# A change to a kernel

A Trainium2 kernel in Tile. Each change is traced through the code before it is run; then its result is given, and at the end why.

## The inputs

From the reference program:

~~~python
D_MODEL = 2048
BATCH = 1
SEQ = 128
DEPTH = 1
DEC_BATCH = 1
DEC_SEQ = 512
PAST_LEN = 128
GRID_W = 64
D_MIX = D_MODEL
D_A = D_MIX // 2
HEAD_A = 64
N_HEADS_A = D_A // HEAD_A
D_B = D_MIX - D_A
N_GROUPS_B = 8
HEAD_B = D_B // N_GROUPS_B
CHUNK = 128
DECAY_LORA = 64
A_LORA = 64
GATE_LORA = 160
C_SHIFT = 3 * D_A + DECAY_LORA + A_LORA + GATE_LORA
P_IN = C_SHIFT + 2 * D_B
D_FF = -(-8 * D_MODEL // (3 * 256)) * 256
RMS_EPS = 1e-6
GN_EPS = HEAD_A * 1e-5
LN_EPS = 1e-5
F32 = jnp.float32
kernel_name = 'hymba_rwkv7_gmlp_flow_step'
_drawn_inputs = setup_inputs
def setup_inputs(seed: int = 0) -> dict:
    key = jax.random.key(seed)
    ks = jax.random.split(key, 32)
    nrm = lambda k, shape, s: jax.random.normal(k, shape, F32) * s
    L = DEPTH
    return {
        'x_prompt': nrm(ks[0], (BATCH, SEQ, D_MODEL), 1.0),
        'x_sample': nrm(ks[1], (DEC_BATCH, DEC_SEQ, D_MODEL), 1.0),
        'state_rwkv': nrm(ks[2], (DEC_BATCH, DEPTH, 2, N_HEADS_A, HEAD_A, HEAD_A), 1.0),
        'c': nrm(ks[3], (DEC_BATCH, D_MODEL), 1.0),
        'c_ctx': nrm(ks[4], (D_MODEL,), 1.0),
        'w_mod': nrm(ks[5], (L, D_MODEL, 6 * D_MODEL), 0.5 * D_MODEL ** -0.5),
        'b_mod': nrm(ks[6], (L, 6 * D_MODEL), 0.02),
        'norm1_g': 1.0 + nrm(ks[7], (L, D_MODEL), 0.05),
        'w_in': nrm(ks[8], (L, D_MODEL, P_IN), D_MODEL ** -0.5),
        'mu_shift': jax.random.uniform(ks[9], (L, 4, C_SHIFT), F32, 0.0, 0.5),
        'w0': jax.random.uniform(ks[10], (L, 2, D_A), F32, -4.0, 1.0),
        'w2': nrm(ks[11], (L, 2, DECAY_LORA, D_A), 0.5 * DECAY_LORA ** -0.5),
        'a0': nrm(ks[12], (L, 2, D_A), 0.5),
        'a2': nrm(ks[13], (L, 2, A_LORA, D_A), 0.5 * A_LORA ** -0.5),
        'g2': nrm(ks[14], (L, GATE_LORA, D_A), GATE_LORA ** -0.5),
        'k_k': 0.85 + nrm(ks[15], (L, D_A), 0.05),
        'k_a': 1.0 + nrm(ks[16], (L, D_A), 0.05),
        'r_k': nrm(ks[17], (L, N_HEADS_A, HEAD_A), 0.1),
        'gn_w': 1.0 + nrm(ks[18], (L, N_HEADS_A, HEAD_A), 0.05),
        'gn_b': nrm(ks[19], (L, N_HEADS_A, HEAD_A), 0.02),
        'gmlp_ln_g': 1.0 + nrm(ks[20], (L, N_GROUPS_B, HEAD_B), 0.05),
        'gmlp_ln_b': nrm(ks[21], (L, N_GROUPS_B, HEAD_B), 0.02),
        'w_spatial': nrm(ks[22], (L, N_GROUPS_B, CHUNK, CHUNK), CHUNK ** -0.5),
        'b_spatial': 1.0 + nrm(ks[23], (L, N_GROUPS_B, CHUNK), 0.05),
        'w_out': nrm(ks[24], (L, D_MIX, D_MODEL), D_MIX ** -0.5),
        'norm2_g': 1.0 + nrm(ks[25], (L, D_MODEL), 0.05),
        'w_ffn_gate': nrm(ks[26], (L, D_MODEL, D_FF), D_MODEL ** -0.5),
        'w_ffn_up': nrm(ks[27], (L, D_MODEL, D_FF), D_MODEL ** -0.5),
        'w_ffn_down': nrm(ks[28], (L, D_FF, D_MODEL), D_FF ** -0.5),
        'final_norm_g': 1.0 + nrm(ks[29], (D_MODEL,), 0.05),
    }
def setup_inputs(seed=0):
    import zlib
    import numpy as np
    out = dict(_drawn_inputs(seed))
    spreads = {}
    factors = {'gn_w': 7.082,
     'gn_b': 21.765,
     'gmlp_ln_g': 7.976,
     'gmlp_ln_b': 31.368,
     'b_spatial': 7.773,
     'norm2_g': 4.023}
    for name, (base, spread) in spreads.items():
        noise = np.random.default_rng([zlib.crc32(name.encode()), seed]).standard_normal(out[name].shape)
        drawn = base * np.exp(spread * noise) if base else spread * noise
        out[name] = __import__('jax').numpy.asarray(drawn.astype(out[name].dtype))
    for name, factor in factors.items():
        out[name] = (out[name] * factor).astype(out[name].dtype)
    return out
~~~

## The kernel

This version passes the check below. Parts that the changes do not touch are left out, as marked.

~~~python
import itertools
import math
from contextlib import ExitStack
import concourse.bass as bass
import concourse.tile as tile
from concourse import mybir
from concourse.masks import make_identity
from concourse._compat import with_exitstack
F32 = mybir.dt.float32
F32R = mybir.dt.float32r
BF16 = mybir.dt.bfloat16
AF = mybir.ActivationFunctionType
# ... lines 13 to 16 left out
P = 128
D = 2048
KB = D // P
T = 640
NT = T // P
HALF = T // 2
CH = 64
NCH = T // CH
# ... lines 25 to 28 left out
DA = 1024
NPAIR = DA // P
# ... lines 31 to 36 left out
LEAD = 2
AMIN = 1.5
ADIV = 12.0
RAW = 4
SMIN = 3.0
GRAN = (1, 3)
SDIV = 9.0
# ... lines 44 to 50 stand in the diff
NREC = 8
CHK = (3, 3, 4, 4, 4, 4)
POOLK = (3,)
LAG = 4
LAST_LAG = 3
ROWO = 4
RAWB = 13
# ... lines 58 to 65 left out
C_MU = 0
# ... lines 67 to 78 left out
F_R, F_G, F_X, F_Z, F_T, REC = 0, 128, 256, 384, 512, 576
class Op:
# ... lines 81 to 83 left out
    def run_of(x):
        n = 1
        for step, count in reversed(list(x.ap)[1 if x.space != DRAM else 0:]):
            if step != n:
# ... lines 88 to 90 left out
    def __init__(self, eng, name, fn, args, kw):
# ... lines 92 to 94 left out
        rest = [x for k, x in [*enumerate(args), *kw.items()] if ap(x) and not any(x is y for y in outs)]
# ... lines 96 to 117 left out
class Kept:
    def __init__(self, pool, bufs=1):
        self.pool, self.bufs, self.past = pool, bufs, {}
    def tile(self, shape, dtype, name, tag=None, bufs=None):
        kw = dict(tag=tag) if tag else {}
        t = self.pool.tile(shape, dtype, name=name, **kw, **({"bufs": bufs} if bufs else {}))
        old = self.past.setdefault(tag or name, [])
        old.append(t.tensor.name)
        if len(old) > (bufs or self.bufs):
            PRED[t.tensor.name] = old[-1 - (bufs or self.bufs)]
        return t
# ... lines 129 to 135 left out
class Ring:
    def __init__(self, pool, tag, bufs):
        self.pool, self.tag, self.bufs, self.live = pool, tag, bufs, []
# ... lines 139 to 142 left out
    def tile(self, shape, dtype, name):
        assert self.free()
        t = self.pool.tile(shape, dtype, tag=self.tag, name=name, bufs=self.bufs)
        self.live.append([t, False])
        return t
    def done(self, t):
        for e in self.live:
            if e[0] is t:
                e[1] = True
class Slots:
# ... lines 153 to 158 left out
    def tile(self, shape, dtype, name):
        tag = self.idle.pop(0)
        t = self.pool.tile(shape, dtype, tag=tag, name=name)
        self.busy[id(t)] = tag, t
        return t
    def done(self, t):
        self.idle.append(self.busy.pop(id(t))[0])
def queue(q):
    while True:
        yield lambda: bool(q)
        yield from q.pop(0)
class Task:
    def __init__(self, gen, prio):
        self.gen, self.prio, self.item, self.over = gen, prio, None, False
        self.step()
    def step(self):
        try:
            self.item = next(self.gen)
            if isinstance(self.item, Op):
                self.item = [self.item]
        except StopIteration:
            self.item, self.over = None, True
    def rank(self):
        return self.prio() if callable(self.prio) else self.prio
class Lister:
    HAND, DRAIN, LAND, RATE = 0.15, 0.2, 1.3, 280e3
    def __init__(self, wide):
        self.clock = dict.fromkeys(("PE", "DVE", "ACT", "POOL", "SP", "DMA"), 0.0)
        self.written, self.used, self.tasks, self.tiling = {}, {}, [], (P, P)
        self.wide = Task(wide, 0)
        self.tasks.append(self.wide)
# ... lines 190 to 209 left out
    def emit(self, task):
        for o in task.item:
# ... lines 212 to 221 left out
            done = end + self.DRAIN * (o.eng == "PE")
            for n in o.writes:
                self.written[n] = (done, by)
            for n in o.reads | o.writes:
                self.used.setdefault(n, {})[by] = done
        task.step()
    def pick(self, eng, tasks):
        now = self.clock[eng]
        c = [(self.ready(t.item), t.rank(), i, t) for i, t in enumerate(tasks)]
        if eng == "PE":
            small = [x for x in c if x[3] is not self.wide and x[0] + SLACK * (x[3].item[0].tiling != self.tiling or self.tiling == (P, P)) <= now]
            wide = [x for x in c if x[3] is self.wide and x[0] <= now]
# ... lines 234 to 239 left out
            if small and (not wide or len(small) >= TOGETHER or now - min(small)[0] >= PATIENCE):
                return now, min(small)[3]
            if wide:
                return now, self.wide
        start = min(max(now, x[0]) for x in c)
        return start, min((x for x in c if max(now, x[0]) <= start), key=lambda x: (x[1], x[0], x[2]))[3]
    def run(self, last=False):
        while not self.wide.over or last:
            for t in self.tasks:
                while callable(t.item) and t.item():
                    t.step()
# ... lines 251 to 254 left out
            if not by:
                assert last
# ... lines 257 to 259 left out
def flow_step(ctx: ExitStack, tc, x_prompt, x_sample, state_rwkv, c, c_ctx, w_mod, b_mod,
# ... lines 261 to 264 left out
    V, S, G, TE = nc.vector, nc.scalar, nc.gpsimd, nc.tensor
# ... lines 266 to 273 left out
    cp = ctx.enter_context(tc.tile_pool(name="const", bufs=1))
    dp = ctx.enter_context(tc.tile_pool(name="dram", bufs=1, space=DRAM))
    cbx = ExitStack()
    cb = cbx.enter_context(tc.tile_pool(name="constb", bufs=1))
# ... lines 278 to 280 left out
    for h in range(2):
        s = slice(CH * h, CH * h + CH)
# ... lines 283 to 286 left out
    V.tensor_tensor_scan(out=mask[:, CH:P], data0=ones16, data1=I2, initial=0.0,
                         op0=ALU.mult, op1=ALU.add)
# ... lines 289 to 295 left out
    def bcast(col, like):
        for _ in like.shape[2:]:
            col = col.unsqueeze(2)
        return col.to_broadcast(list(like.shape))
# ... lines 300 to 302 left out
    modc = {g: cp.tile([P, KB, 2], F32, name=f"modc{g}") for g in (2, 3, 4, 5)}
    cT = cb.tile([P, 2 * KB + 32], F32, name="cT")
    d_o = dp.tile([KB, P, T], F32, name="d_o")
    d_x1 = dp.tile([KB, P, T], F32, name="d_x1")
# ... lines 307 to 313 left out
    st = ctx.enter_context(tc.tile_pool(name="st", bufs=3, side="right"))
    def split(src, nk):
        n = 512 // nk
        raw = st.tile([P, nk, n], F32, tag="raw", name="raw", bufs=3)
        hi = st.tile([P, nk, n], F32R, tag="hi", name="hi")
        lo = st.tile([P, nk, n], F32R, tag="lo", name="lo")
        nc.sync.dma_start(raw, src.rearrange("(k p) n -> p k n", p=P))
        S.copy(hi, raw)
        V.tensor_sub(lo, raw, hi.bitcast(F32))
        return hi, lo
    def mod_cols(pspool, ms, out, tag="pt"):
        pt = pspool.tile([P, 4, P], F32, tag=tag, name="ptm")
        for cb in range(4):
            TE.transpose(pt[:, cb, :], ms[:, cb * P:(cb + 1) * P], ident)
        src = pt.rearrange("p cb (j r) -> p j cb r", r=32)
        for v in range(2):
# ... lines 330 to 345 stand in the diff
                mybir.DependencyClass.NoSync, mybir.DependencyReason.DATA), reason="chain")
    hp = ExitStack()
    hpool = hp.enter_context(tc.tile_pool(name="hpool", bufs=1))
    junk = hpool.tile([P, D], F32, tag="h_hi", name="junk")
    xall = hpool.tile([P, NT, D], F32, tag="h_lo", name="xall")
# ... lines 351 to 357 stand in the diff
        p0b = ph.enter_context(tc.tile_pool(name="p0b", bufs=2))
        wmp = ph.enter_context(tc.tile_pool(name="wmp", bufs=5))
        psx = ExitStack()
        ps0 = psx.enter_context(tc.tile_pool(name="ps0", bufs=6, space=PSUM))
        for t in range(NT):
            nc.sync.dma_start(xall[:, t, :], xrows(t))
# ... lines 364 to 372 left out
        S.activation(th0, crow, AF.Tanh, scale=0.5)
        V.tensor_scalar(th0, th0, 0.5, 0.5, op0=ALU.mult, op1=ALU.add)
        V.tensor_mul(crow, crow, th0)
        pc = ps0.tile([P, 4, P], F32, tag="pt", name="pc")
        TE.transpose(pc[:, 0, 0:32], crow, ident[0:32, 0:32])
        G.memset(cT, 0.0)
        cT3 = cT[:, 0:2 * KB].rearrange("p (k v) -> p k v", v=2)
        V.tensor_copy(cT3[:, :, 0], pc[:, 0, 0:16])
        V.tensor_copy(cT3[:, :, 1], pc[:, 0, 16:32])
        xnT = p0.tile([P, KB, T], F32, name="xnT")
        for t in range(NT):
            xt = xall[:, t, :]
            ss = p0b.tile([P, 1], F32, name="ss")
            S.activation(junk, xt, AF.Square, accum_out=ss)
# ... lines 387 to 390 left out
            for q in range(4):
                pt = ps0.tile([P, 4, P], F32, tag="pt", name="ptx")
                for b in range(4):
                    TE.transpose(pt[:, b, :], xt[:, (4 * q + b) * P:(4 * q + b + 1) * P], ident)
                (S.copy if q % 2 else V.tensor_copy)(xnT[:, 4 * q:4 * q + 4, t * P:(t + 1) * P], pt)
        pp = ps0.tile([P, 4, P], F32, tag="pt", name="pp")
        TE.transpose(pp[:, 0, 0:48], rowC, ident[0:48, 0:48])
        bmod = p0.tile([P, 2, KB], F32, name="bmod")
# ... lines 399 to 422 left out
        def params():
            pp = ptE.tile([P, 4, P], F32, tag="ptE", name="pp")
            TE.transpose(pp[:, 0, :], rowA, ident)
            TE.transpose(pp[:, 1, :], rowB, ident)
            V.tensor_copy(prm[:, 0:nA], pp[:, 0, 0:nA])
            V.tensor_copy(prm[:, nA:C_N1], pp[:, 1, 0:C_N1 - nA])
            V.tensor_copy(prm[:, C_N2:NPRM], pp[:, 1, C_N2 - nA:NPRM - nA])
        psx.close()
# ... lines 431 to 437 stand in the diff
            pm = pm_.tile([P, 512], F32, tag="pmod", name=f"pm{g}")
            V.memset(pm, 0.0)
            for q in range(4):
                wt = wmp.tile([P, 4, 512], F32, tag="wmod", name="wt")
                nc.sync.dma_start(wt, w_mod[0, 512 * q:512 * q + 512, g * D + 512 * j:g * D + 512 * j + 512]
                                  .rearrange("(i p) n -> p i n", p=P))
                for i in range(4):
                    k = 2 * (4 * q + i)
                    TE.matmul(pm[32 * i:32 * i + 2, :], cT[:, k:k + 2], wt[:, i, :],
# ... lines 447 to 449 left out
            S.copy(ms, pm)
            yield
            pt = ptE.tile([P, 4, P], F32, tag="ptE", name="ptm")
            for cb in range(4):
                TE.transpose(pt[:, cb, :], ms[:, cb * P:(cb + 1) * P], ident)
            m = mc[:, g, 4 * j:4 * j + 4, :]
            V.tensor_reduce(out=m, in_=pt.rearrange("p cb (i r) -> p cb r i", r=32)[:, :, 0:2, :],
                            axis=AX.X, op=ALU.add)
            V.tensor_tensor(out=m, in0=m, in1=bc(bmod[:, g, 4 * j:4 * j + 4]), op=ALU.add)
# ... lines 459 to 473 stand in the diff
            for kb in range(4 * j, 4 * j + 4):
                hf = p0b.tile([P, T], F32, name="hf")
                for (lo, hi, v) in SEG:
                    V.tensor_scalar(hf[:, lo:hi], xnT[:, kb, lo:hi], mc[:, 1, kb, v:v + 1],
                                    mc[:, 0, kb, v:v + 1], op0=ALU.mult, op1=ALU.add)
                S.copy(h_hi[:, kb, :], hf)
                V.tensor_sub(h_lo[:, kb, :], hf, h_hi[:, kb, :].bitcast(F32))
            prods = products(j)
            if j == 1:
                rows()
            if j == 2:
                params()
# ... lines 486 to 492 stand in the diff
    osl = lambda h: slice(64 * (1 - h), 64 * (1 - h) + 64)
    lo32 = lambda h: slice(64 * (1 - h), 64 * (1 - h) + 32)
    hi32 = lambda h: slice(64 * (1 - h) + 32, 64 * (1 - h) + 64)
    scan1 = bk.tile([P, HALF], BF16, name="scan1", bufs=1)
    V.memset(scan1, 1.0)
    V.memset(scan1.rearrange("p (c t) -> p c t", t=CH)[:, :, 0:1], 0.0)
    waM = bk.tile([P, 2, T], F32R, name="waM", bufs=1)
    c0l = bk.tile([P, 27], F32, name="c0l", bufs=1)
    c0c = bk.tile([P, 27], F32, name="c0c", bufs=1)
    def mucol(m, b):
        col = C_MU + 24 * m + b if b < 24 else (C_MU2 + 2 * m + b - 24 if b < 26 else C_MU3 + m)
        return prm[:, col:col + 1]
    for (dst, a, n) in ((slice(0, 24), C_MU, 24), (slice(24, 26), C_MU2, 2), (slice(26, 27), C_MU3, 1)):
        V.tensor_add(c0c[:, dst], prm[:, a:a + n], prm[:, a + n:a + 2 * n])
        V.tensor_add(c0l[:, dst], prm[:, a + 2 * n:a + 3 * n], prm[:, a + 3 * n:a + 4 * n])
# ... lines 508 to 510 left out
    w0h = bk.tile([P, 32], F32, name="w0h", bufs=1)
    V.tensor_scalar_mul(w0h, prm[:, C_W0:C_W0 + 32], 0.5)
    kah = bk.tile([P, 8], F32, name="kah", bufs=1)
    V.tensor_scalar_mul(kah, prm[:, C_KA:C_KA + 8], 0.5)
    ka1 = bk.tile([P, 8], F32, name="ka1", bufs=1)
# ... lines 516 to 519 left out
    class Mixer:
        def __init__(self):
            self.q, self.left, self.budget, self.done, self.apart = [], 0.0, 0.0, 0, False
# ... lines 523 to 526 left out
        def run(self, budget, many=True):
            if self.apart and not many or wide[0] < self.hold:
# ... lines 529 to 531 left out
            while self.budget > 0 and self.q:
                try:
                    c = next(self.q[0])
                    if isinstance(c, int):
                        self.hold, self.budget = wide[0] + c, 0.0
# ... lines 537 to 542 left out
                except StopIteration:
                    self.q.pop(0)
                    self.done += 1
# ... lines 546 to 550 left out
                self.run(1e9)
            self.left = self.budget = 0.0
        def finish(self, i):
            self.until(lambda: self.done > i)
        def until(self, ready):
            while self.q and not ready():
# ... lines 557 to 563 stand in the diff
            yield oS.activation(dst[:, lo:hi], pr[:, lo:hi], AF.Copy, scale=(c0c if v else c0l)[:n, b:b + 1])
        def add(o, i, m):
            return oV.scalar_tensor_tensor(out=o, in0=i, scalar=mucol(m, b)[:n, :], in1=o, op0=ALU.mult, op1=ALU.add)
        d3, q3 = v3(dst), v3(pr)
        yield add(d3[:, :, 1:CH], q3[:, :, 0:CH - 1], 0)
        yield add(d3[:, :, 0:CH - 1], q3[:, :, 1:CH], 1)
        yield add(dst[:, 576:577], pr[:, 575:576], 0)
        yield add(dst[:, 575:576], pr[:, 576:577], 1)
        yield add(dst[:, CH:LAT], pr[:, 0:LAT - CH], 2)
        yield add(dst[:, 0:LAT - CH], pr[:, CH:LAT], 3)
    def low_rank(pr, b, n):
        z = bk.tile([P, T], F32, tag="zr", name="zl", bufs=2)
        yield from shifted(z, pr, b, n)
# ... lines 577 to 588 left out
    def head_sums(src, evac):
        for hf in range(2):
            s = slice(HALF * hf, HALF * hf + HALF)
# ... lines 592 to 595 left out
            slots.done(ps)
    def turned(src, dst, name):
        for (t0, t1) in ((0, 4), (4, 5)):
# ... lines 599 to 601 left out
            yield oS.copy(dst[:, t0:t1, :], ps[:, 0:t1 - t0, :])
            slots.done(ps)
    class Pair:
        pass
    pairs = [Pair() for _ in range(NPAIR)]
    def take_r(pr, p, read):
        o = pairs[p]
        zr = bk.tile([P, T], F32, tag="zr", name="zr", bufs=2)
        yield from shifted(zr, pr, p)
        o.zr = zr
    def take_v(pr, p, read):
        o = pairs[p]
        yield lambda: done["zv"] == p
        o.zv = bk.tile([P, T], F32, tag="zv", name="zv", bufs=1)
        yield from shifted(o.zv, pr, 16 + p)
        read()
        vt = bp.tile([P, NT, P], F32, tag="vt", name="vt", bufs=1)
        yield from turned(o.zv, vt, "pvt")
        yield oQ.dma_start(d_vt[p, 0].rearrange("(q t) v -> t q v", t=P), vt)
        yield oQ.dma_start(c3(d_vt[p, 1]), c3(d_vt[p, 0])[:, ::-1])
    def take_k(pr, p, read):
        o = pairs[p]
        o.GB, o.dd = {}, {}
        zk = bk.tile([P, T], F32, tag="zk", name="zk")
        yield from shifted(zk, pr, 8 + p)
        read()
        nkk = bk.tile([P, T], F32, tag="nkk", name="nkk", bufs=1)
        yield oV.tensor_scalar_mul(nkk, zk, prm[:, C_KK + p:C_KK + p + 1])
        sq = bk.tile([P, T], F32, tag="t1", name="sqk", bufs=2)
# ... lines 631 to 634 left out
        rk = gs.tile([P, NT, 2], F32, name="rk")
        yield oV.tensor_scalar_max(rk, pn, 1e-24)
        slots.done(pn)
        yield oG.tensor_tensor(out=rk, in0=rk, in1=bcast(mhalf, rk), op=ALU.pow)
        rb = bp.tile([P, NT, 2, CH], F32, tag="t2", name="rb", bufs=1)
        yield oS.copy(rb, rk.unsqueeze(3).to_broadcast([P, NT, 2, CH]))
        for (c0, c1) in ((0, 4), (4, 5)):
# ... lines 642 to 644 left out
            s = slice(c0 * P, c1 * P)
            yield oV.scalar_tensor_tensor(out=nkk[:, s], in0=nkk[:, s], scalar=-1.0,
                                         in1=ps[:, 0:c1 - c0, :].rearrange("p t c -> p (t c)"), op0=ALU.mult, op1=ALU.mult)
            slots.done(ps)
        fs = bk.tile([P, T], F32, tag="fs", name="fs", bufs=1)
        for d in range(2):
            rev = (lambda ap: ap[:, :, ::-1]) if d else (lambda ap: ap)
            last = 0 if d else CH - 1
            sg = bk.tile([P, T], F32, tag="t1", name="sg", bufs=2)
            tha = bp.tile([P, T], F32, tag="t3", name="tha", bufs=1)
            for hf in range(2):
                s = slice(HALF * hf, HALF * hf + HALF)
                for h, dst in enumerate((sg, tha)):
# ... lines 658 to 660 left out
                    yield [oT.matmul(ps, w[:, h, :], waM[:, h, s], start=i == 0, stop=i == 1) for i, w in enumerate(wl[p, d])]
                    c = 16 * h + 8 * d + p
                    yield oS.activation(dst[:, s], ps, AF.Tanh, scale=0.5, bias=w0h[:, c:c + 1])
                    slots.done(ps)
            del wl[p, d]
            yield oS.activation(sg, sg, AF.Copy, scale=0.5, bias=0.5)
            L = bp.tile([P, T], F32, tag="t2", name="L", bufs=1)
            for lo in (0, HALF):
                s = slice(lo, lo + HALF)
                o_, i_ = (L[:, s][:, ::-1], sg[:, s][:, ::-1]) if d else (L[:, s], sg[:, s])
                yield oV.tensor_tensor_scan(out=o_, data0=scan1, data1=i_, initial=0.0, op0=ALU.mult, op1=ALU.add)
            gam = bk.tile([P, T], F32, tag="t1", name="gam", bufs=2)
# ... lines 673 to 677 left out
            yield lambda: gone["R"] == n
            R = bz.tile([P, NCH, 2, CH], F32, tag="R", name="R")
            ra = rev(R[:, :, 0, :])
# ... lines 681 to 686 left out
            f = fs if d == 0 else bk.tile([P, T], F32, tag="t1", name="f", bufs=2)
            yield oS.activation(f, tha, AF.Identity, scale=kah[:, p:p + 1], bias=ka1[:, p:p + 1])
            zr = o.zr
            yield oV.tensor_mul(rev(R[:, :, 1, :]), v3(zr), g3)
            yield oQ.dma_start(d_S[p, :, d, :, F_R:F_R + P], R.rearrange("p c s t -> p c (s t)"))
            yield oV.scalar_tensor_tensor(out=tha, in0=tha, scalar=1.0, in1=nkk, op0=ALU.add, op1=ALU.mult)
            yield oV.tensor_mul(f, f, zk)
            yield lambda: gone["X"] == n
            X = bz.tile([P, NCH, 2, CH], F32, tag="X", name="X", bufs=1)
            yield oV.scalar_tensor_tensor(out=rev(X[:, :, 1, :]), in0=v3(tha), scalar=-0.5, in1=i3, op0=ALU.mult, op1=ALU.mult)
            yield oV.tensor_mul(rev(X[:, :, 0, :]), v3(f), i3)
            qT.append(tail(p, d, R, X))
            if d:
                yield oV.tensor_add(fs, fs, f)
        yield oV.scalar_tensor_tensor(out=fs, in0=fs, scalar=prm[:, C_RK + p:C_RK + p + 1], in1=zr,
                                     op0=ALU.mult, op1=ALU.mult)
        zv = o.zv
        bv = bp.tile([P, T], F32, tag="t3", name="bv", bufs=1)
        yield from head_sums(fs, lambda ps, s: oV.tensor_mul(bv[:, s], ps, zv[:, s]))
        done["zv"] += 1
        yield oQ.dma_start(d_bv[p], bv)
    wl, done = {}, {"zv": 0}
    def low_weights():
        for n in range(2 * NPAIR):
            p, d = divmod(n, 2)
            raw = bk.tile([P, 2, P], F32, tag="wlr", name="wlr", bufs=1)
            for h, w in enumerate((w2, a2)):
                yield oQ.dma_start(raw[:, h, :], w[0, d, :, p * P:(p + 1) * P].unsqueeze(0).to_broadcast([2, 64, P]))
            yield lambda: not wl
            wh, lo = (bk.tile([P, 2, P], F32R, tag=n, name=n, bufs=1) for n in ("wh", "wl"))
# ... lines 717 to 719 left out
    gone = {"R": 0, "X": 0, "A": 0}
    def tail(p, d, R, X):
# ... lines 722 to 751 left out
    def turned_x(p, d, X):
        for (c0, c1) in ((0, 4), (4, 8), (8, NCH)):
# ... lines 754 to 760 left out
            dst = d_S[p, :, d, c0:c1, F_X:F_X + P]
# ... lines 762 to 765 left out
    def first_z(p, d, GA):
        Z = bz.tile([P, NCH, 2, CH], F32, tag="Z", name="Z")
# ... lines 768 to 770 left out
        for c0 in (0, 5):
# ... lines 772 to 777 left out
            for h in range(2):
                yield oS.copy(Z[osl(h), c0:c0 + 5, h, :], ps[osl(h)])
            slots.done(ps)
        yield oQ.dma_start(d_S[p, :, d, :, F_Z:F_Z + P], Z.rearrange("p c h v -> p c (h v)"))
    def gelu2(xx):
        sq = bp.tile([P, T], F32, tag="u2", name="gq", bufs=1)
        yield oS.activation(sq, xx, AF.Square)
        yield oV.tensor_scalar(sq, sq, GC1, 1.0, op0=ALU.mult, op1=ALU.add)
        yield oV.tensor_mul(sq, sq, xx)
        yield oS.activation(sq, sq, AF.Tanh, scale=GC0)
        yield oV.scalar_tensor_tensor(out=xx, in0=sq, scalar=1.0, in1=xx, op0=ALU.add, op1=ALU.mult)
    vts = [None] * 8
    def take_gv(vv, g, read):
        lng, lnb, wsp = (gs.tile([P, P], F32, tag=n, name=n) for n in ("lng", "lnb", "wsp"))
# ... lines 792 to 794 left out
        yield from gelu2(vv)
# ... lines 796 to 798 left out
        wspT = gs.tile([P, P], F32, name="wspT")
        yield oS.copy(wspT, pw[:, 0, :])
        slots.done(pw)
        vt = bp.tile([P, NT, P], F32, tag="vt2", name="vt2", bufs=1)
        yield from turned(vv, vt, "pvt2")
        bc = lambda ap: ap.unsqueeze(2).to_broadcast([P, NT, P])
        mn = gs.tile([P, NT], F32, name="gmn")
        yield oV.tensor_reduce(out=mn, in_=vt, axis=AX.X, op=ALU.add)
        yield oV.tensor_scalar_mul(mn, mn, 1.0 / P)
        yield oV.tensor_tensor(out=vt, in0=vt, in1=bc(mn), op=ALU.subtract)
        sq = bp.tile([P, NT, P], F32, tag="u2", name="gsq", bufs=1)
        yield oS.activation(sq, vt, AF.Square)
        va = gs.tile([P, NT], F32, name="gva")
        yield oV.tensor_reduce(out=va, in_=sq, axis=AX.X, op=ALU.add)
        yield oV.tensor_scalar(va, va, 1.0 / P, 4.0 * LN_EPS, op0=ALU.mult, op1=ALU.add)
        rstd = gs.tile([P, NT], F32, name="grs")
        yield oG.tensor_tensor(out=rstd, in0=va, in1=bcast(mhalf, va), op=ALU.pow)
        yield oV.tensor_tensor(out=vt, in0=vt, in1=bc(rstd), op=ALU.mult)
        fb = lambda ap: ap.unsqueeze(1).to_broadcast([P, NT, P])
        yield oV.tensor_tensor(out=vt, in0=vt, in1=fb(lng), op=ALU.mult)
        yield oV.tensor_tensor(out=vt, in0=vt, in1=fb(lnb), op=ALU.add)
        vts[g] = (vt, wspT)
    def take_gu(uu, g, read):
        bsp = gs.tile([P, P], F32, tag="wsp", name="bsp")
        yield oQ.dma_start(bsp, b_spatial[0, g].partition_broadcast(P))
        yield from gelu2(uu)
        vt, wspT = vts[g]
        sp = bp.tile([P, NT, P], F32, tag="u2", name="sp", bufs=1)
        for (t0, t1) in ((0, 4), (4, 5)):
# ... lines 828 to 832 left out
            slots.done(ps)
        yield oV.scalar_tensor_tensor(out=uu, in0=uu, scalar=0.5, in1=sp.rearrange("p t n -> p (t n)"),
                                     op0=ALU.mult, op1=ALU.mult)
        yield oQ.dma_start(d_o[8 + g], uu)
    A1_ = bp.tile([P, 2, NCH, 32], F32, name="A1_")
    TB = bp.tile([P, 2, NCH, 2, 32], F32, name="TB")
    mx2 = bk.tile([80, 2, 2, 16, 16], F32, name="mx2", bufs=1)
    mx3 = bk.tile([80, 2, 64], F32, name="mx3", bufs=1)
    gi = bk.tile([80, 2, 16, 16], F32, name="gi", bufs=1)
# ... lines 842 to 844 left out
    def solve(p):
# ... lines 846 to 862 left out
        d2 = db.tile([8, 2, NCH, 2, 16, 16], F32, tag="d2", name="d2")
# ... lines 864 to 866 left out
    def merge(p, d2):
# ... lines 868 to 877 left out
        for d in range(2):
            GBd = GB[d]
            TF = bp.tile([P, NCH, CH], F32, tag="TF", name="TF")
# ... lines 881 to 883 left out
            def blk(lhs, rhs, rows=range(4)):
                ps = slots.tile([P, NCH, 32], F32, "pblk")
                four = []
                for cc in range(NCH):
                    for a_ in rows:
                        s = slice(32 * a_, 32 * a_ + 32)
# ... lines 890 to 892 left out
            M1 = bp.tile([P, NCH, 32], F32, tag="M1", name="M1")
# ... lines 894 to 897 left out
            slots.done(ps)
# ... lines 899 to 903 left out
            slots.done(ps)
# ... lines 905 to 910 left out
            slots.done(ps)
            M2 = bp.tile([P, NCH, 32], F32, tag="M1", name="M2")
# ... lines 913 to 919 left out
            slots.done(ps)
# ... lines 921 to 927 left out
            slots.done(ps)
            yield oG.dma_start(d_S[p, :, d, :, F_T:F_T + CH], TF)
            merged.append(p)
        yield oG.memset(TB[:, :, :, 0, 0:16], 0.0)
    def mod_all():
        n = 0
# ... lines 934 to 940 stand in the diff
                yield [oT.matmul(pm[32 * j:32 * j + 2, :], cT[:, 2 * kb:2 * kb + 2], quad[:, j, :],
                                start=(kb == 0), stop=(kb == KB - 1), tile_position=(0, 32 * j)) for j in range(4)]
            ms = bk.tile([P, 4, 512], F32, tag="mraw", name=f"ms{g}", bufs=1)[:, 0, :]
            yield oG.memset(ms, 0.0)
            for j in range(4):
                for v in range(2):
# ... lines 947 to 956 left out
            slots.done(pt)
    qA, qB, qS, qM, qT, qR, qX, qZ = [], [], [], [], [], [], [], []
    blocks = [(FIRST[i], lambda h, read, i=i, n=n: low_rank(h, 24 + i, n), qA) for i, n in enumerate((P, P, 32))]
    def block(col, fn, i, q):
        blocks.append((col, lambda pr, read: fn(pr, i, read), q))
    g = 0
    for p in range(NPAIR):
        block(P * p, take_r, p, qR)
        block(2 * DA + P * p, take_v, p, qR)
        block(DA + P * p, take_k, p, qA)
        while g < GORD[p]:
            block(CSH + DA + P * g, take_gv, g, qB)
            block(CSH + P * g, take_gu, g, qB)
            g += 1
    pieces = [(b, q) for b in range(len(blocks)) for q in range(4)]
    N0 = 4 * len(FIRST)
    parts, praw = {}, []
    def take(b, halves):
        yield prw.free
        pr = prw.tile([P, T], F32, "praw")
        for hf in range(2):
            yield oS.copy(pr[:, HALF * hf:HALF * hf + HALF], halves[hf])
            big.done(halves[hf])
        def task():
            yield from blocks[b][1](pr, lambda: prw.done(pr))
            prw.done(pr)
        blocks[b][2].append(task())
    def fetch():
        for n in range(N0, len(pieces)):
            b, q = pieces[n]
            yield rwr.free
            raw = rwr.tile([P, 4, P], F32, "raw")
            yield oQ.dma_start(raw, w_in[0, q * 512:(q + 1) * 512, blocks[b][0]:blocks[b][0] + P].rearrange("(k p) n -> p k n", p=P))
            praw.append(raw)
    def parted():
        for n in range(N0, len(pieces)):
            yield lambda: praw
            raw = praw.pop(0)
            yield hir.free
            hi = hir.tile([P, 4, P], F32R, "hi")
            yield oS.copy(hi, raw)
            yield lor.free
            lo = lor.tile([P, 4, P], F32R, "lo")
            yield oV.tensor_sub(lo, raw, hi.bitcast(F32))
            rwr.done(raw)
            parts[n] = hi, lo
    def wides():
        for n in range(N0, len(pieces)):
# ... lines 1005 to 1007 left out
            if q == 0:
                halves = []
            for hf in range(2):
                if q == 0:
                    yield big.free
                    halves.append(big.tile([P, HALF], F32, "big"))
                s = slice(HALF * hf, HALF * hf + HALF)
                for k in range(4):
                    kb = 4 * q + k
                    yield [oT.matmul(halves[hf], hi[:, k, :], h_hi[:, kb, s], start=(kb == 0), stop=False),
                           oT.matmul(halves[hf], hi[:, k, :], h_lo[:, kb, s], start=False, stop=False),
                           oT.matmul(halves[hf], lo[:, k, :], h_hi[:, kb, s], start=False, stop=(kb == KB - 1))]
                    wide[0] += 1
            hir.done(hi)
            lor.done(lo)
            if q == 3:
                qE.append(take(b, halves))
# ... lines 1025 to 1038 stand in the diff
    big, slots = Ring(Kept(pb), "big", 3), Slots(Kept(pk), "g", 4)
    with tc.manual_schedule(engines={getattr(mybir.EngineType, e) for e in ("PE", "DVE", "Activation", "Pool", "SP")}):
        plan = Lister(wides())
        plan.add(queue(qE), 0)
        plan.add(fetch(), 1)
        plan.add(parted(), lambda: 1 if len(parts) < 1 else 6)
        plan.add(queue(qA), 2)
        plan.add(low_weights(), 2)
        plan.add(queue(qR), 2)
        plan.add(queue(qT), 2)
        plan.add(queue(qX), 2)
        plan.add(queue(qZ), 2)
        plan.add(queue(qM), 3)
        plan.add(queue(qS), 4)
        plan.add(queue(qB), 5)
        plan.add(mod_all(), 5)
        plan.run()
# ... lines 1056 to 1061 stand in the diff
    xau, xal = (xax.enter_context(tc.tile_pool(name=n, bufs=1, side="right")) for n in ("xau", "xal"))
    class xap:
        @staticmethod
        def tile(shape, dtype, tag, name):
            pool = xau if tag in UPPER else xal
            return pool.tile(shape, dtype, tag=tag, name=name)
    UPPER = [f"x1_{m}" for m in range(6)] + ["rs2"]
    x1T = [xap.tile([P, T], F32, tag=f"x1_{m}", name="x1T") for m in reversed(range(KB))][::-1]
    rsp = xap
    xep = xex.enter_context(tc.tile_pool(name="xep", bufs=1, side="right"))
    obp = [obx.enter_context(tc.tile_pool(name=n, bufs=1, side="right")) for n in ("oba", "obb")]
    pbig = obx.enter_context(tc.tile_pool(name="pbig", bufs=2, space=PSUM))
    o_hi, o_lo = {}, {}
    def o_load(kb):
        o_hi[kb], o_lo[kb] = (obp[kb % 8 // 4].tile([P, T], F32R, tag=f"{n}{kb % 8}", name=n) for n in ("oh", "ol"))
        raw = o_lo[kb].bitcast(F32)
        nc.sync.dma_start(raw, d_o[kb])
        S.copy(o_hi[kb], raw)
        V.tensor_sub(o_lo[kb], raw, o_hi[kb].bitcast(F32))
    def wout(m, q):
        halves = [pbig.tile([P, HALF], F32, tag="big", name="big") for _ in range(2)]
        r0 = (8 + 4 * q) * P
        hi, lo = split(w_out[0, r0:r0 + 4 * P, m * P:(m + 1) * P], 4)
        for hf in range(2):
            s = slice(HALF * hf, HALF * hf + HALF)
            for k in range(4):
                kb = 8 + 4 * q + k
                TE.matmul(halves[hf], hi[:, k, :], o_hi[kb][:, s], start=(k == 0), stop=False)
                TE.matmul(halves[hf], hi[:, k, :], o_lo[kb][:, s], start=False, stop=False)
                TE.matmul(halves[hf], lo[:, k, :], o_hi[kb][:, s], start=False, stop=(k == 3))
                yield 0.4
            add_out(m, halves, hf)
    def add_out(m, halves, hf=None):
        for (lo, hi, v) in ((0, HALF, 0), (HALF, LAT, 0), (LAT, T, 1)):
            if hf is not None and lo // HALF != hf:
                continue
            dst = x1T[m][:, lo:hi]
            o = HALF * (lo // HALF)
            V.scalar_tensor_tensor(out=dst, in0=halves[lo // HALF][:, lo - o:hi - o], scalar=modc[2][:, m, v:v + 1],
                                   in1=dst, op0=ALU.mult, op1=ALU.add)
    with ExitStack() as ph:
        rw = ph.enter_context(tc.tile_pool(name="rw", bufs=1))
        sm = ph.enter_context(tc.tile_pool(name="sm", bufs=2))
        pws = ph.enter_context(tc.tile_pool(name="pws", bufs=2, space=PSUM))
        pu = ph.enter_context(tc.tile_pool(name="pu", bufs=1, space=PSUM))
        po = ph.enter_context(tc.tile_pool(name="po", bufs=1, space=PSUM))
        py = ph.enter_context(tc.tile_pool(name="py", bufs=1, space=PSUM))
# ... lines 1109 to 1112 left out
        S.copy(gh, gl.bitcast(F32))
# ... lines 1114 to 1117 left out
        S.copy(gq, gr)
        for k in (1, 3):
            s = slice(32 * k, 32 * k + 32)
# ... lines 1121 to 1123 left out
        U = [Set() for _ in range(NPAIR)]
        def flip(cc):
            a, b = cc[0], NCH + cc[1]
            return slice(a, b + 1, b - a)
        seqs = {False: list(zip(LATC, LATC[::-1])), True: list(zip(CTXC, CTXC[::-1]))}
        recs, todo = {}, []
        for p in range(NPAIR):
            for step in range(len(LATC)):
                for ctx_ in (False, True):
                    if step < len(seqs[ctx_]):
                        todo.append((OFF * p + 1 + 3 * step, p, ctx_, step))
        todo.sort()
        def load_next():
            if todo:
                _, p, ctx_, step = todo.pop(0)
                r = rw.tile([P, 2, REC], F32, tag="rec", name="rec", bufs=NREC)
                nc.sync.dma_start(r, d_S[p].rearrange("p d c f -> p (d c) f")[:, flip(seqs[ctx_][step])])
                recs[p, ctx_, step] = r
# ... lines 1142 to 1144 left out
        def swap(src):
            ps = pws.tile([P, 2, CH], F32, tag="ws", name="swap")
            for d in range(2):
                for h in range(2):
                    TE.matmul(ps[hsl(h), d, :], src[hsl(h), d, :], I2[hsl(h), :], start=True, stop=True)
# ... lines 1150 to 1152 left out
        def recur(p):
# ... lines 1154 to 1161 left out
            def outputs():
# ... lines 1163 to 1165 left out
                def states(e, r, ST, **kw):
                    for d in range(2):
                        for h in range(2):
                            TE.matmul(ys[d][hsl(h), e, :], r[hsl(h), d, F_R + CH:F_R + P], ST[hsl(h), d, :], **kw)
                def chunk(e, r, **kw):
                    for d in range(2):
                        for h in range(2):
                            TE.matmul(ys[d][hsl(h), e, :], r[:, d, F_G + CH * h:F_G + CH * h + CH],
                                      r[:, d, F_Z + CH * h:F_Z + CH * h + CH], **kw)
                for e, (cc, r, ST) in enumerate(late):
# ... lines 1176 to 1183 left out
                for e, (cc, r, ST) in enumerate(late):
                    for d in range(2):
                        S.activation(u.Y[:, d, cc[d], :], ys[d][:, e, :], AF.Copy, accum_out=u.ys[:, d, cc[d]:cc[d] + 1])
                    load_next()
                late.clear()
            for step in range(len(LATC)):
                act = [c for c in chains if step < len(seqs[c[0]])]
                Ws = []
                for ctx_, ST in act:
                    r = recs[p, ctx_, step]
# ... lines 1194 to 1197 left out
                    for d in range(2):
                        for h in range(2):
                            TE.matmul(w_ps[osl(h), d, :], r[hsl(h), d, F_R:F_R + CH], ST[hsl(h), d, :],
# ... lines 1201 to 1208 left out
                for (ctx_, ST), W in zip(act, Ws):
                    r = recs[p, ctx_, step]
                    ups = pu.tile([P, 2, CH], F32, tag="u", name="u_ps")
                    for d in range(2):
                        for h in range(2):
                            q = osl(h)
                            TE.matmul(ups[q, d, :], r[q, d, F_T:F_T + CH],
# ... lines 1216 to 1218 left out
                    S.copy(r[64:128, :, F_Z:F_Z + CH], ups[64:128])
# ... lines 1220 to 1248 left out
        def finish(p):
# ... lines 1250 to 1274 left out
            for (a, b) in hv:
# ... lines 1276 to 1282 left out
                dst = v3(bv)[:, a:b, :]
# ... lines 1284 to 1323 left out
        for _ in range(4):
# ... lines 1325 to 1330 left out
        for _ in range(NREC - 4):
# ... lines 1332 to 1347 left out
        for kb in range(6):
            o_load(kb)
        m2.drain()
        for kb in (6, 7):
            o_load(kb)
    xcx, xdx = ExitStack(), ExitStack()
    X = {}
    t1, t2 = slice(0, HALF), slice(HALF, T)
    PORD = (1, 2, 3, 7, 5, 6, 4)
# ... lines 1357 to 1369 left out
        X[i, j] = x
    rs = rsp.tile([P, T], F32, tag="rs2", name="rs2")
    def first_half(j):
        for kb in (j, j + 8):
# ... lines 1374 to 1383 left out
        for n, q, _ in PLAIN:
            for w, k0 in ((w_ffn_gate, 0), (w_ffn_gate, 8), (w_ffn_up, 0), (w_ffn_up, 8)):
                pool, bufs = (gus[0], RAWB) if gus else (st, 3)
                raw = pool.tile([P, 4, P], F32, tag="raw", name="raw", bufs=bufs)
# ... lines 1388 to 1393 left out
    def parts(raw, nk=4):
        pool, kw = (gus[-1], dict(bufs=1)) if gus and next(turn4) == 3 else (st, {})
        hi = pool.tile([P, 4, P], F32R, tag="hi", name="hi", **kw)
        lo = pool.tile([P, 4, P], F32R, tag="lo", name="lo", **kw)
# ... lines 1398 to 1407 left out
        V.tensor_tensor(out=modc[4], in0=modc[4],
                        in1=prm[:, C_N2:C_N2 + KB].unsqueeze(2).to_broadcast([P, KB, 2]), op=ALU.mult)
# ... lines 1410 to 1421 left out
                raw = st.tile([P, 4, P], F32, tag="raw", name="raw", bufs=3)
# ... lines 1423 to 1425 left out
                hi = pool.tile([P, 4, P], F32R, tag="hi", name="hi", **kw)
                lo = pool.tile([P, 4, P], F32R, tag="lo", name="lo", **kw)
# ... lines 1428 to 1432 left out
        for hf in range(2):
# ... lines 1434 to 1436 left out
                ps = pool.tile([P, HALF], F32, tag="big", name="big")
# ... lines 1438 to 1457 left out
        for _ in range(2):
# ... lines 1459 to 1469 left out
        for kb, i in ((j, 5), (j + 8, 4)):
# ... lines 1471 to 1486 left out
    pP = ctx.enter_context(tc.tile_pool(name="pP", bufs=8, space=PSUM))
# ... lines 1488 to 1507 left out
                        CP[n, u, h] = pP.tile([P, 512], F32, tag="P", name="C")[:, 0:HALF]
# ... lines 1509 to 1516 left out
    def plain_out(n, h):
        if h == 0:
            acts.append(xap.tile([P, T], F32, tag=f"x1_{6 + n}", name="act"))
        pa, dst = tmp("pa"), acts[n][:, (t1, t2)[h]]
# ... lines 1521 to 1553 left out
        return pP.tile([P, 512], F32, tag="P", name=f"P{i}")[:, 0:HALF], False
    ahead = []
    def seven(b11, b12, b21, b22, x, hook, nk=4, bank=fresh, last=True, then=()):
        def combine(out, a, b):
            combined(out, a, b, nk)
        t3 = [st.tile([P, 4, P], F32, tag="raw", name="t3", bufs=3) for _ in b11]
# ... lines 1560 to 1568 left out
        for o, i in enumerate(PORD):
            ps, filled = bank(i)
            nq = len(b11)
            for q in range(nq):
# ... lines 1573 to 1575 left out
                elif then:
                    step = then.pop(0)
# ... lines 1578 to 1652 left out
                    raw = gu.tile([P, 4, P], F32, tag="raw", name="raw", bufs=RAWB)
# ... lines 1654 to 1658 left out
    for _ in range(9):
# ... lines 1660 to 1742 left out
    for _ in range(2):
# ... lines 1744 to 1752 left out
    slot = lambda n, i: acc[:, n, (i - 1) * HALF:i * HALF]
    def seg(h):
        return ((0, HALF, 0),) if h == 0 else ((0, LAT - HALF, 0), (LAT - HALF, HALF, 1))
    class Sum:
# ... lines 1757 to 1760 left out
        def __call__(self, o, p):
            dst = slot(self.n, PORD[o])
# ... lines 1763 to 1774 left out
    class Last:
# ... lines 1776 to 1810 left out
        def rows(self):
            n, cs = self.n, self.cs
            for q0 in (0, 2, 4):
                nt = min(2, NT - q0)
                pr = pP.tile([P, 2, 256], F32, tag="P", name="prd")
# ... lines 1816 to 1835 left out
    held = {}
# ... lines 1837 to 1839 left out
        final, turn, after = c == NC - 1, s % 8 == 7 and c < NC - 1, s % 8 == 0 and c > 0
# ... lines 1841 to 1874 left out
    for _, work in later:
# ... lines 1876 to 1880 left out
    V.tensor_reduce(out=rs, in_=sse, axis=AX.X, op=ALU.add)
# ... lines 1882 to 1899 left out
def kernel(**inputs):
# ... lines 1901 to 1907 left out
    for name in _INS:
        a = _np.ascontiguousarray(inputs[name])
        arrays[f"in_{name}_dram"] = a
        args.append(nc.dram_tensor(f"in_{name}_dram", a.shape, _mybir.dt.from_np(a.dtype), kind="ExternalInput").ap())
    for i, (shape, dtype) in enumerate(_OUTS):
        dt = _mybir.dt.from_np(_np.dtype(dtype))
        args.append(nc.dram_tensor(f"out_{i}_dram", shape, dt, kind="ExternalOutput").ap())
# ... lines 1915 to 1919 left out
~~~

## The check

Each version is built for the chip and then run in the instruction-level simulator with its race detector on. The run must end, and the outputs must be finite and agree with the reference within bounds. A version can fail by a data race, a semaphore race, a deadlock, NaN or inf, wrong values, a read of memory that it has not written, or a refusal by the build. The simulator fills memory that was never written with NaN and refuses most reads of bytes that still belong to an earlier tile. Tile gives a tile its slot at its first write; tiles of one tag take their slots in the order in which the code first writes them, while other ready work may be reordered; a deadlock over slots is found when the kernel is built.

## Change 1, to the kernel above

~~~diff
--- before.py
+++ after.py
@@ -44,7 +44,7 @@
 HOLD = 68
 WAIT = 20
 SUBST = 4.6
-MODR = 19.0
+MODR = 18.0
 TOGETHER = 2
 PATIENCE = 2.0
 SLACK = 1.0
@@ -330,16 +330,14 @@
             V.tensor_copy(out.rearrange("p (j cb) v -> p j cb v", cb=4)[:, :, :, v],
                           src[:, :, :, v])
     wide = [0]
-    def win(halves, q, hi, lo, hfs=(0, 1), step=lambda k: None):
-        for hf in hfs:
-            s = slice(HALF * hf, HALF * hf + HALF)
-            for k in range(4):
-                kb = 4 * q + k
-                TE.matmul(halves[hf], hi[:, k, :], h_hi[:, kb, s], start=(kb == 0), stop=False)
-                TE.matmul(halves[hf], hi[:, k, :], h_lo[:, kb, s], start=False, stop=False)
-                TE.matmul(halves[hf], lo[:, k, :], h_hi[:, kb, s], start=False, stop=(kb == KB - 1))
-                wide[0] += 1
-                step(k)
+    def win(ps, q, hi, lo, hf, start, stop):
+        s = slice(HALF * hf, HALF * hf + HALF)
+        for k in range(4):
+            kb = 4 * q + k
+            TE.matmul(ps, hi[:, k, :], h_hi[:, kb, s], start=start and k == 0, stop=False)
+            TE.matmul(ps, hi[:, k, :], h_lo[:, kb, s], start=False, stop=False)
+            TE.matmul(ps, lo[:, k, :], h_hi[:, kb, s], start=False, stop=stop and k == 3)
+            wide[0] += 1
     def chain(made):
         for a, b in zip(made, made[1:]):
             tc.add_manual_dep(b.ins, a.ins.name, mybir.DependencyInfo(
@@ -351,7 +349,11 @@
     pmx, pex, pbx = ExitStack(), ExitStack(), ExitStack()
     pm_ = pmx.enter_context(tc.tile_pool(name="pm_", bufs=1, space=PSUM))
     ptE = pex.enter_context(tc.tile_pool(name="ptE", bufs=1, space=PSUM))
-    FIRST = (3072, 3200, 3328)
+    FIRST = (3072, 3200, 3328, 0, 2 * DA, DA)
+    KEEP = (1, 4)
+    bzx = ExitStack()
+    bz = Kept(bzx.enter_context(tc.tile_pool(name="bz", bufs=1, side="right")))
+    early = [t[:, i, :] for t in [bz.tile([P, 2, T], F32, tag=n, name="early") for n in ("R", "X", "Z")] for i in range(2)]
     with ExitStack() as ph:
         ph.enter_context(tc.manual_schedule(engines={mybir.EngineType.PE}))
         p0 = ph.enter_context(tc.tile_pool(name="p0", bufs=1))
@@ -431,7 +433,7 @@
         h_hi = hpool.tile([P, KB, T], F32R, tag="h_hi", name="h_hi")
         h_lo = hpool.tile([P, KB, T], F32R, tag="h_lo", name="h_lo")
         pe = pex.enter_context(tc.tile_pool(name="pe", bufs=6, space=PSUM))
-        early = [[pe.tile([P, HALF], F32, tag="big", name="big") for _ in range(2)] for _ in FIRST]
+        kept = {b: [pe.tile([P, HALF], F32, tag="kept", name="kept", bufs=4) for _ in range(2)] for b in KEEP}
         mc = p0.tile([P, 2, KB, 2], F32, name="mc")
         bc = lambda ap: ap.unsqueeze(2).to_broadcast([P, 4, 2])
         def quarter(g, j):
@@ -459,15 +461,26 @@
             if g == 1:
                 V.tensor_tensor(out=m, in0=m, in1=bc(prm[:, C_N1 + 4 * j:C_N1 + 4 * j + 4]), op=ALU.mult)
         def products(j):
-            for col, halves in zip(FIRST, early):
+            for b, col in enumerate(FIRST):
                 hi, lo = split(w_in[0, j * 512:(j + 1) * 512, col:col + P], 4)
                 for hf in range(2):
-                    win(halves, j, hi, lo, (hf,))
+                    dst = early[b][:, HALF * hf:HALF * hf + HALF]
+                    if b in KEEP:
+                        win(kept[b][hf], j, hi, lo, hf, j == 0, j == 3)
+                        if j == 3:
+                            S.copy(dst, kept[b][hf])
+                    else:
+                        ps = pe.tile([P, HALF], F32, tag="big", name="big", bufs=2)
+                        win(ps, j, hi, lo, hf, True, True)
+                        if j == 0:
+                            S.copy(dst, ps)
+                        else:
+                            V.tensor_add(dst, ps, dst)
                     yield
         prods = iter(())
         for j in range(4):
             for i, _ in enumerate(itertools.chain(quarter(1, j), quarter(0, j))):
-                if i in (2, 3, 4, 6, 7, 8):
+                if i in (2, 3, 4, 6, 7, 8, 9):
                     next(prods, None)
             for _ in prods:
                 pass
@@ -486,7 +499,7 @@
         for _ in prods:
             pass
     v3 = lambda ap: ap.rearrange("p (c t) -> p c t", t=CH)
-    bk, bp, gs, bz = (hp.enter_context(tc.tile_pool(name=n, bufs=1)) for n in ("bk", "bp", "gs", "bz"))
+    bk, bp, gs = (hp.enter_context(tc.tile_pool(name=n, bufs=1)) for n in ("bk", "bp", "gs"))
     db = hp.enter_context(tc.tile_pool(name="db", bufs=2, space=DRAM))
     BQ = nc.gpsimd
     hsl = lambda h: slice(64 * h, 64 * h + 64)
@@ -557,7 +570,7 @@
                 self.hold, self.budget = 0, 0.0
                 self.run(0.01)
     oV, oS, oG, oT, oQ = (Deferred(*x) for x in (("DVE", V), ("ACT", S), ("POOL", G), ("PE", TE), ("SP", nc.sync)))
-    bk, bp, gs, bz, db = Kept(bk), Kept(bp), Kept(gs), Kept(bz), Kept(db, 2)
+    bk, bp, gs, db = Kept(bk), Kept(bp), Kept(gs), Kept(db, 2)
     def shifted(dst, pr, b, n=P):
         dst, pr = dst[:n, :], pr[:n, :]
         for (lo, hi, v) in SEG:
@@ -934,7 +947,7 @@
         for g in (2, 4, 3, 5):
             pm = pm_.tile([P, 512], F32, tag="pmod", name=f"pm{g}")
             for kb in range(KB):
-                yield lambda: wide[0] >= 96 + MODR * n
+                yield lambda: wide[0] >= 192 + MODR * n
                 n += 1
                 quad = bk.tile([P, 4, 512], F32, tag="mraw", name="wt", bufs=1)
                 yield oQ.dma_start(quad.rearrange("p j n -> p (j n)"), w_mod[0, kb * P:(kb + 1) * P, g * D:(g + 1) * D])
@@ -1025,14 +1038,9 @@
     qE = []
     prw = Ring(bp, "praw", RAW)
     rwr, hir, lor = (Ring(Kept(st, 3), n, 3) for n in ("raw", "hi", "lo"))
-    for b, halves in enumerate(early):
-        pr = prw.tile([P, T], F32, "praw")
-        for hf in range(2):
-            S.copy(pr[:, HALF * hf:HALF * hf + HALF], halves[hf])
-        def task(b=b, pr=pr):
-            yield from blocks[b][1](pr, lambda: prw.done(pr))
-            prw.done(pr)
-        qA.append(task())
+    for b, pr in enumerate(early):
+        assert blocks[b][0] == FIRST[b]
+        (qR if b == 4 else qA).append(blocks[b][1](pr, lambda: None))
     pex.close()
     pb = pbx.enter_context(tc.tile_pool(name="pb", bufs=3, space=PSUM))
     pk = pbx.enter_context(tc.tile_pool(name="pk", bufs=1, space=PSUM))
@@ -1056,6 +1064,7 @@
     plan.run(last=True)
     assert not (qT or qA or qB or qS or qM or qE or qR or qX or qZ) and len(merged) == 2 * NPAIR
     hp.close()
+    bzx.close()
     pbx.close()
     pmx.close()
     xax, xex, obx = ExitStack(), ExitStack(), ExitStack()
~~~

### Trace

1. The hunks in order.
 - `MODR` 19.0 → 18.0.
 - `win` now takes one PSUM tile, one half, and `start`/`stop`; the `step` hook goes.
 - `FIRST` grows to six columns and `KEEP = (1, 4)`. Pool `bz` opens earlier, on the right, as `Kept`. Tags R, X, Z get `[P, 2, T]` F32 tiles, giving six `early` views.
 - PSUM pool `pe`: tag `kept` with 4 buffers, replacing six `big` tiles.
 - `products` evacuates into `early`, `big` now has 2 buffers, and the interleave set gains 9.
 - The later `bz` pool and its `Kept` wrap go.
 - `mod_all` threshold: 96 → 192.
 - The praw copies go; the blocks read `early` directly, with b 4 on `qR` and the rest on `qA`.
 - `bzx.close()` is added after `hp.close()`.

2. `win`. For b=1, hf=0: j=0 starts at k=0, j=1 and j=2 carry neither flag, and j=3 stops at k=3, giving 48 matmuls in one group. For b=0 each j is its own group of 12, started at k=0 and stopped at k=3. Does a start in one group clear another's bits? Each tile is 1280 bytes padded to a bank, so every group has its own bank. The Trainium skill's PSUM page limits the clear to that bank. Closed.

3. PSUM banks: `pm_` 1, `ptE` 1, `kept` 4, `big` 2, which is 8 of 8. `psx.close()` precedes `pe`. `kept` makes exactly four tiles, so none rotates.

4. `big` rotation. b=0 uses slots 0 and 1, b=2 hf=0 needs slot 0 again. Its earlier reader is `S.copy(dst, ps)` at j=0 or `V.tensor_add(dst, ps, dst)` afterwards. That reader needs only matmuls already earlier in the fixed PE order. For j>0 the add also needs the previous j's write of `dst`, again earlier. No cycle is visible. The add has one PSUM input and one SBUF input, which is legal for VectorE, and writes fp32 SBUF.

5. First writes of `early`. Views 0, 2, 3 and 5 are written at j=0 and added to at j=1, 2, 3. Views 1 and 4 are written at j=3 by `S.copy(dst, kept[b][hf])`. Both halves, columns 0–319 and 320–639, are covered, so nothing unwritten is read. The last `for _ in prods: pass` drains j=3 before the readers are listed.

6. The interleave. `products(j)` yields 12 times; the next quarter pair takes up to 7 and `for _ in prods` takes the rest. A generator that is not advanced enough is still drained before it is replaced.

7. Column match. `blocks` is 3072, 3200, 3328, then 0 (r), 2·DA (v), DA (k). `FIRST` is the same list and the assert checks it. `N0 = 24`, so fetch, parted and wides start at block 6 with q=0. No piece is skipped or repeated.

8. Counter. `products` adds 6·2·4·4 = 192 to `wide[0]`, equal to the new base. There are 3+24+16 = 43 blocks, 43·32 = 1376 at the end. The last of 64 thresholds is 192 + 18·63 = 1326, below 1376. With 19 it would be 1389 and never met; the `MODR` edit resolves that.

9. Slot reuse in `bz`. `R` is `[P, 10, 2, 64]` F32 = 5120 bytes, as is `[P, 2, 640]`. The first R and X writes are in `take_k` p=0 on `qA`, after low_rank 0, 1, 2 and `take_r`, which read views 0–3. Those reads are listed first. Z is first written by `first_z`, downstream of the `tail` that `take_k` queues. View 5 is read at the start of that same `take_k`, and view 4 by `take_v`, first on `qR` at equal priority with `done["zv"] == 0` already true. Its eight or so reads come far ahead of Z. `Kept` wraps the pool from its first tile, so `PRED` names the early tensors.

10. Does `take_k` 0 meet `zv = o.zv` before it exists? It sits at the end, after two direction passes; `take_v` sets it on its first real step. `zr` is set by `take_r`, ahead in the same queue.

11. Tag `zr`, two buffers, is the delicate order. `qA` gives z0, z1, z2, zr0; `qR` gives v0, then r1. Could zr1 come ahead of zr0? r1 needs at least block 6's 32 groups, its copy into praw and all of v0. zr0 needs three short low-rank tasks. `take_v` 1 waits for `done["zv"] == 1`, so r2 cannot overtake `take_k` 0. With zr0 first, zr1 takes z2's slot and zr2 takes zr0's slot after its last read. The GORD values and the body of `low_rank` are left out; the timing favours the good order but does not prove it.

12. Weights for the now earlier `take_k` 0: it reads `wl[p, d]`, and the lines just before the matmul are left out, so any wait there is unseen. `low_weights` runs at the same priority from the start.

13. SBUF in the first phase, per partition: h_hi, h_lo, xnT and wmp (5·8192) are 40960 each, 163840. `st` is 3·3·2048 = 18432, `hf` 5120, the tags R, X and Z of bz 15360. The sum is 202752, to which `ms`, the row tiles, parameters, masks and identity are added. Two `ms` buffers would be 4096 and the rest several KiB more. Their sizes are mostly left out, so the total cannot be formed; it is tight. In the later phase bz merely moves sides.

14. Pool order: on the right bz lies above `st`, and `bzx.close()` runs before `xau`, `xal` open on the right. praw in `Ring` keeps its four slots and starts empty, which only frees waits; the removed `prw.done` calls belonged to removed praw tiles.

15. Weighing. No definite fault was found. The remaining doubts are space in the first phase (a refusal) and the `zr` order (a deadlock). The riskiest new access is the first write of R, X and Z over the early views; it closes with the queue order of `qA` and the `gone` and tail chain, except over view 4, read from `qR`, where it rests on timing. The forecast is that the version passes.

Verdict before the run: it passes the check (chance of passing: 70 in 100).

### Result

The version passed the check. It also gave the right result on a Trainium2 chip.

## Why change 1 passed

A near version deadlocked:

~~~text
DeadlockException: Deadlock detected!
Tile pm0_812 (needed by I-813, InstMemset from kernel.py::441) is waiting for a slot of tag 'pmod' of pool 'pm_' (bufs=1); all of that tag's slots are held by pm1_724.
Tile early_116 (needed by I-598, InstTensorCopy from kernel.py::476) is waiting for a slot of tag 'X' of pool 'bz' (bufs=1); all of that tag's slots are held by early_115.
Tile big_656 (needed by I-657, InstMatmult from kernel.py::337) is waiting for a slot of tag 'big' (without tag= or offset=, a tile's tag is its name) of pool 'pe' (bufs=2); all of that tag's slots are held by big_585, big_606.
[cut]
~~~

From that version to this one:

~~~diff
--- before.py
+++ after.py
@@ -354,5 +354,5 @@
     bzx = ExitStack()
     bz = Kept(bzx.enter_context(tc.tile_pool(name="bz", bufs=1, side="right")))
-    early = [bz.tile([P, 2, T], F32, tag=t, name="early")[:, i, :] for t in ("R", "X", "Z") for i in range(2)]
+    early = [t[:, i, :] for t in [bz.tile([P, 2, T], F32, tag=n, name="early") for n in ("R", "X", "Z")] for i in range(2)]
     with ExitStack() as ph:
         ph.enter_context(tc.manual_schedule(engines={mybir.EngineType.PE}))
@@ -1041,5 +1041,5 @@
     for b, pr in enumerate(early):
         assert blocks[b][0] == FIRST[b]
-        blocks[b][2].append(blocks[b][1](pr, lambda: None))
+        (qR if b == 4 else qA).append(blocks[b][1](pr, lambda: None))
     pex.close()
     pb = pbx.enter_context(tc.tile_pool(name="pb", bufs=3, space=PSUM))
~~~

The riskiest place is how six `early` views share three tags of `bz`, each with one slot. `for n in ("R", "X", "Z")]` makes one `[P, 2, T]` tile per tag, and `t[:, i, :]` takes two views of it, so no `early` write waits for another `early` tile.

The near version put `bz.tile(...)` inside the loop over `i`, which made six tiles, two per tag. By its order, `for t in ("R", "X", "Z") for i in range(2)`, `early_115` is block 2 and `early_116` is block 3. At j=0, block 3's `S.copy(dst, ps)` (the copy I-598) needs the X slot. Block 2's tile still has `V.tensor_add(dst, ps, dst)` at j=1, 2, 3 and its later read ahead, so it cannot be released. The copy never runs and its `big` tile is never freed. The message then shows `big_656` and `pm0_812` waiting, likely consequences in the fixed PE order.

The deciding rule, from the code and the message: a one-slot tag cannot hold two tiles that are live together. Later R, X and Z tiles follow the early reads: views 0 to 3 by `qA` order, view 5 at the start of `take_k`, and view 4 from `qR`, by listing order.

The trace in hindsight. The forecast was right. Step 9 decided most of it, with step 5: one tile per tag, every view written before it is read, and later R, X and Z tiles coming after the reads. Neither step set this against two tiles per tag, the fault of the near version. Recounted: 202752 bytes in step 13, and 192, 1376, 1326 and 1389 in step 8. The result settles the space doubt of step 13 and the `zr` order of step 11 for this build. Steps 11, 12 and 13 rested on left-out lines: the body of `low_rank`, the wait before `wl[p, d]`, and the small tiles. Step 9's claim that view 4's reads come "far ahead of Z" was an estimate of timing.

To carry over. When accumulators are moved into slots of a pool with one buffer per tag, count the `tile()` calls per tag, not the views. Two tiles of one such tag that are both updated across a loop cannot both be live.
